# A change to a kernel

A Trainium2 kernel in Tile. Each change is traced through the code before it is run; then its result is given, and at the end why.

## The inputs

From the reference program:

~~~python
D_MODEL = 1024
BATCH = 1
SEQ = 512
DEPTH = 1
GRID_W = 64
CTX_LEN = 256
NA_HEADS = 8
NA_HEAD_DIM = 64
NA_WIN_ROWS = 8
NA_WIN_COLS = 16
GDN_HEADS = 4
GDN_HEAD_DIM = 128
GDN_CONV = 5
GDN_CHUNK = 64
D_FF = 2816
N_MOD = 9
ROPE_THETA = 10000.0
LN_EPS = 1e-6
NORM_EPS = 1e-6
DEEPNORM_ALPHA = (2 * DEPTH) ** 0.25
DEEPNORM_BETA = (8 * DEPTH) ** -0.25
NA_W = NA_HEADS * NA_HEAD_DIM
GDN_W = GDN_HEADS * GDN_HEAD_DIM
IN_SIZES = (NA_W, NA_W, NA_W, 3 * GDN_W, GDN_W, 2 * GDN_HEADS, 2 * GDN_HEADS, D_MODEL, D_MODEL)
kernel_name = 'hybrid_natten_gdn_macaron_dit_layer'
_drawn_inputs = setup_inputs
def setup_inputs(seed: int = 0) -> dict:
    key = jax.random.key(seed)
    ks = jax.random.split(key, 22)
    f32 = jnp.float32
    def nrm(k, shape, scale=1.0):
        return jax.random.normal(k, shape, f32) * scale
    n_in = sum(IN_SIZES)
    dt = jnp.exp(jax.random.uniform(ks[14], (DEPTH, 2, GDN_HEADS), f32, math.log(1e-3), math.log(1e-1)))
    return {
        'x': nrm(ks[0], (BATCH, SEQ, D_MODEL)),
        'c': nrm(ks[1], (BATCH, D_MODEL)),
        'ctx': nrm(ks[2], (BATCH, CTX_LEN, D_MODEL)),
        'c_ctx': nrm(ks[3], (D_MODEL,)),
        'w_ada': nrm(ks[4], (DEPTH, D_MODEL, N_MOD * D_MODEL), 0.5 * D_MODEL ** -0.5),
        'b_ada': nrm(ks[5], (DEPTH, N_MOD * D_MODEL), 0.02),
        'ln_g': 1.0 + nrm(ks[6], (DEPTH, 3, D_MODEL), 0.02),
        'ln_b': nrm(ks[7], (DEPTH, 3, D_MODEL), 0.02),
        'ffn1_w_in': nrm(ks[8], (DEPTH, D_MODEL, 2 * D_FF), D_MODEL ** -0.5),
        'ffn1_w_out': nrm(ks[9], (DEPTH, D_FF, D_MODEL), DEEPNORM_BETA * D_FF ** -0.5),
        'w_in': nrm(ks[10], (DEPTH, D_MODEL, n_in), D_MODEL ** -0.5),
        'na_rpb': nrm(ks[11], (DEPTH, NA_HEADS, 2 * NA_WIN_ROWS - 1, 2 * NA_WIN_COLS - 1), 0.1),
        'gdn_conv_w': nrm(ks[12], (DEPTH, GDN_CONV, 3 * GDN_W), GDN_CONV ** -0.5),
        'gdn_a_log': jnp.log(jax.random.uniform(ks[13], (DEPTH, 2, GDN_HEADS), f32, 1.0, 16.0)),
        'gdn_dt_bias': dt + jnp.log(-jnp.expm1(-dt)),
        'gdn_norm_w': 1.0 + nrm(ks[15], (DEPTH, GDN_HEAD_DIM), 0.02),
        'w_pa': nrm(ks[16], (DEPTH, NA_W, D_MODEL), NA_W ** -0.5),
        'w_pb': nrm(ks[17], (DEPTH, GDN_W, D_MODEL), GDN_W ** -0.5),
        'w_o': nrm(ks[18], (DEPTH, D_MODEL, D_MODEL), DEEPNORM_BETA * D_MODEL ** -0.5),
        'ffn2_w_in': nrm(ks[19], (DEPTH, D_MODEL, 2 * D_FF), D_MODEL ** -0.5),
        'ffn2_w_out': nrm(ks[20], (DEPTH, D_FF, D_MODEL), DEEPNORM_BETA * D_FF ** -0.5),
    }
def setup_inputs(seed=0):
    import zlib
    import numpy as np
    out = dict(_drawn_inputs(seed))
    spreads = {}
    factors = {'ctx': 5.743,
     'c_ctx': 3.452,
     'b_ada': 7.221,
     'na_rpb': 8.0,
     'gdn_a_log': 5.941,
     'gdn_dt_bias': 3.325,
     'gdn_norm_w': 8.0}
    for name, (base, spread) in spreads.items():
        noise = np.random.default_rng([zlib.crc32(name.encode()), seed]).standard_normal(out[name].shape)
        drawn = base * np.exp(spread * noise) if base else spread * noise
        out[name] = __import__('jax').numpy.asarray(drawn.astype(out[name].dtype))
    for name, factor in factors.items():
        out[name] = (out[name] * factor).astype(out[name].dtype)
    return out
~~~

## The kernel

This version passes the check below. Parts that the changes do not touch are left out, as marked.

~~~python
import math
from contextlib import ExitStack
import numpy as np
import concourse.bass as bass
import concourse.tile as tile
from concourse import mybir
F32 = mybir.dt.float32
F32R = mybir.dt.float32r
AF = mybir.ActivationFunctionType
ALU = mybir.AluOpType
AX = mybir.AxisListType.X
PSUM = bass.MemoryType.PSUM
DRAM = bass.MemoryType.DRAM
P = 128
D = 1024
KT = D // P
NX = 512
NCT = 256
NF = 22
HF = NF // 2
EPS = 1e-6
ALPHA = 2.0 ** 0.25
NEG = -1.0e30
NA_C0 = (0, 8, 24, 32)
# ... lines 25 to 27 left out
C_ID = 0
# ... lines 29 to 40 left out
    tiles, idx = [], {}
# ... lines 42 to 46 left out
WIN_COLS, WIN_IDX = _win_index()
def body(ctx, tc, I, out, dbg=None):
    nc = tc.nc
    V, S, G, T = nc.vector, nc.scalar, nc.gpsimd, nc.tensor
    dbg = dbg or {}
    def pool(name, side="left", space=None):
        kw = dict(name=name, bufs=1, reuse_waits="tile")
        if space is not None:
            kw["space"] = space
        else:
            kw["side"] = side
        g = tc.tile_pool(**kw)
        st = ExitStack()
        p = st.enter_context(g)
        return p, st.close
    uid = [0]
    def tl(p, shape, tag, bufs=1, dt=F32):
        uid[0] += 1
        return p.tile(list(shape), dt, name=f"{tag}_{uid[0]}", tag=tag, bufs=bufs)
# ... lines 66 to 70 left out
    ident = cst[:, C_ID:C_ID + P]
# ... lines 72 to 77 left out
    def rsqrt_eps(sp, src, n, scale=None):
# ... lines 79 to 93 left out
    def ln_norm(sp, dst, src, act=False, eng=V):
        mv, rs = ln_stats(sp, src)
        if act:
            nb = tl(sp, [P, 1], "nb", 4)
            V.scalar_tensor_tensor(nb[:], mv[:, 0:1], -1.0, rs[:], op0=ALU.mult, op1=ALU.mult)
            S.activation(dst, src[:], AF.Identity, bias=nb[:, 0:1], scale=rs[:, 0:1])
        else:
            eng.tensor_scalar(dst, src[:], mv[:, 0:1], rs[:, 0:1], op0=ALU.subtract, op1=ALU.mult)
    def split(src, hi, lo, eng=None):
        S.copy(hi, src)
        V.tensor_tensor(lo, src, hi.bitcast(F32), ALU.subtract)
    def to_u(tp, pp, xn, uh, ul, c0, scale, shift, bufs=1, tag="ps", pb=8):
        u32 = tl(tp, [P, KT, P], "u32", bufs)
        for hb in range(2):
            ps = tl(pp, [P, 4, P], tag, pb)
            for q in range(4):
                k = hb * 4 + q
                T.transpose(ps[:, q, :], xn[:, k * P:(k + 1) * P], ident)
            for q in range(4):
                k = hb * 4 + q
                S.activation(u32[:, k, :], ps[:, q, :], AF.Identity, bias=shift[:, k:k + 1], scale=scale[:, k:k + 1])
        split(u32[:], uh[:, :, c0:c0 + P], ul[:, :, c0:c0 + P])
    class Stream:
        def __init__(self, wp, srcs, bufs, ahead):
            self.wp, self.srcs, self.bufs, self.ahead = wp, list(srcs), bufs, ahead
            self.q, self.i, self.extra = [], 0, {}
        def fill(self, n):
            while len(self.q) < n and self.i < len(self.srcs):
                src, p, bufs = self.srcs[self.i], self.wp, self.bufs
                if isinstance(src, tuple):
                    if src[1] not in self.extra:
# ... lines 125 to 135 stand in the diff
            self.fill((self.ahead if ahead is None else ahead) + 1)
            return self.q.pop(0)
    def mm3(ps, wh, wl, uh, ul, nk=KT, kw=P):
        for k in range(nk):
            a, b = wh[:, k * kw:k * kw + P], wl[:, k * kw:k * kw + P]
# ... lines 141 to 147 stand in the diff
            hh, hl = hs[i]
            first, last = done[t] == 0, done[t] == len(hs) - 1
            done[t] += 1
            sl = slice(t * P, (t + 1) * P)
            for d in range(2):
                T.matmul(banks[t][d][:], hh[:, sl], wh[:, d * 512:(d + 1) * 512], start=first, stop=False)
            for d in range(2):
# ... lines 155 to 168 stand in the diff
            tail = [(i, ws.get(0)) for i in range(n - kl, n)]
# ... lines 170 to 175 stand in the diff
            ps = tl(pp, [P, 512], "ps", 8)
            for q in range(4):
                k = hb * 4 + q
                T.transpose(ps[:, q * P:(q + 1) * P], cols[:, k:k + 1].broadcast_to([P, P]), ident)
            S.activation(dst[:, hb * 512:(hb + 1) * 512], ps[:], AF.Copy, scale=scale)
    def load_ln(p, i):
        g = tl(p, [P, D], "lng")
        b = tl(p, [P, D], "lnb")
        nc.sync.dma_start(g[:], I["ln_g"][i:i + 1, :].broadcast_to([P, D]))
        nc.sync.dma_start(b[:], I["ln_b"][i:i + 1, :].broadcast_to([P, D]))
        return g, b
    def post_ln(sp, t, g, b):
        mv, rs = ln_stats(sp, t)
        V.scalar_tensor_tensor(t[:], t[:], mv[:, 0:1], g[:], op0=ALU.subtract, op1=ALU.mult)
        V.scalar_tensor_tensor(t[:], t[:], rs[:, 0:1], b[:], op0=ALU.mult, op1=ALU.add)
    def ffn_unit(tp, pp, A, B, uh, ul, n, hh, hl):
        pa = tl(pp, [P, n], "ps", 8)
        pb = tl(pp, [P, n], "ps", 8)
        mm3(pa[:], A[0], A[1], uh, ul)
        mm3(pb[:], B[0], B[1], uh, ul)
        glu(tp, pa, pb, n, hh, hl)
# ... lines 197 to 201 left out
    def dot_cols(tp, raw, crow, col, c):
        pr = tl(tp, [P, D], "adap")
# ... lines 204 to 209 left out
    def ada_gen(tp, wp, crow):
        for sec in range(2, 9):
            which = [(0, colx)] + ([(1, colc)] if sec < 5 else [])
            sl = slice(sec * 8, sec * 8 + 8)
            for k in range(KT):
                raw = tl(wp, [P, D], "wr", 3)
# ... lines 216 to 225 left out
    wp, close_wp = pool("w1")
# ... lines 227 to 229 left out
    uxh = tl(up, [P, KT, NX], "uxh", 1, F32R)
    uxl = tl(up, [P, KT, NX], "uxl", 1, F32R)
    uch = tl(up, [P, KT, NCT], "uch", 1, F32R)
    ucl = tl(up, [P, KT, NCT], "ucl", 1, F32R)
    def rows(w, ks):
        return [w[k * P:(k + 1) * P, :] for k in ks]
# ... lines 236 to 238 left out
    tp, close_tp = pool("t1")
# ... lines 240 to 245 left out
    def modulate_k(pp, kind, k):
        w, col, uh, ul, n = (0, colx, uxh, uxl, NX) if kind == "x" else (1, colc, uch, ucl, NCT)
        for sec in range(2):
            raw = tl(wp, [P, D], "wr", 3)
# ... lines 250 to 254 left out
        ps = tl(pp, [P, n], "ps", PSB[0])
# ... lines 256 to 280 left out
    w0, acc0 = [], []
    def start_f(f):
        for j in range(2):
            raw = tl(wp, [P, D], "wr", 3)
            nc.sync.dma_start(raw[:], I["up1"][2 * f + j])
            if 2 * f + j < 3:
                hi, lo = tl(wp, [P, D], "wh", 3, F32R)[:], tl(wp, [P, D], "wl", 3, F32R)[:]
            else:
                hi, lo = [tl(hxp, [P, 2, NX], "hx", HF, F32R)[:].rearrange("p a n -> p (a n)") for _ in range(2)]
# ... lines 290 to 293 left out
        (wh, wl), ps, sl = w0[i], acc0[i][:], slice(k * P, (k + 1) * P)
# ... lines 295 to 304 left out
    hx, hc = [], []
# ... lines 306 to 310 left out
    pp, close_pp = pool("pp1", space=PSUM)
    ws = Stream(wp, order1(), 3, 1)
# ... lines 313 to 323 left out
        for _ in range(n):
            next(ada, None)
    accx = [tl(ap_, [P, D], f"ax{t}") for t in range(4)]
# ... lines 327 to 331 left out
    def up_phase(hx, hc, fs):
        for f in fs:
            A, B = ws.get(), ws.get()
# ... lines 335 to 341 left out
    gp, close_gp = pool("g1")
    for kind, n, hs, acc, col in (("x", 4, hx, accx, colx), ("c", 2, hc, accc, colc)):
        g = tl(gp, [P, D], "g")
        bcast_cols(pp, g, secs(col, 2), 0.5)
        banks, tail = down(pp, ws, hs, n, 2 if kind == "x" else 0, tail if kind == "c" else ())
        for t in range(n):
            xr = tl(gp, [P, D], "xr", 1)
            nc.sync.dma_start(xr[:], tok_src(kind, t))
            for d in range(2):
                sl = slice(d * 512, (d + 1) * 512)
# ... lines 352 to 354 left out
    hx, hc = up_phase([], [], range(HF, NF))
    for _ in ada:
# ... lines 357 to 359 left out
    lp, close_lp = pool("l1")
    gx = tl(lp, [P, D], "g")
    bcast_cols(pp, gx, secs(colx, 2), 0.5)
    x1d = tl(dp, [4, P, D], "x1d")
    def evac1(p, banks, acc, out, g):
        for t in range(len(banks)):
            for d in range(2):
                sl = slice(d * 512, (d + 1) * 512)
# ... lines 368 to 370 left out
    def finish1(p, pp, kind, t, h, lng, lnb, uh, ul, tag="ps", pb=8):
        col = colx if kind == "x" else colc
        post_ln(p, h, lng, lnb)
        if kind == "x":
            nc.sync.dma_start(x1d[t], h[:])
        if f"x1{kind}" in dbg:
            nc.sync.dma_start(dbg[f"x1{kind}"][t * P:(t + 1) * P, :], h[:])
        y = tl(p, [P, D], "y1", 2)
        ln_norm(p, y[:], h, act=True)
        to_u(p, pp, y, uh, ul, t * P, secs(col, 4), secs(col, 3), 1, tag, pb)
    wp2, close_wp2 = pool("w1b")
    ws.extra["tail"] = (wp2, 4)
    bx, tail = down(pp, ws, hx, 4, KL1)
    close_hxp()
    ux, close_ux = pool("u2x", "right")
    uc, close_uc = pool("u2c", "right")
    fc, close_fc = pool("fc", "right")
    uxh = tl(ux, [P, KT, NX], "uxh", 1, F32R)
    uxl = tl(ux, [P, KT, NX], "uxl", 1, F32R)
    uch = tl(uc, [P, KT, NCT], "uch", 1, F32R)
# ... lines 391 to 399 stand in the diff
    evac1(lp, bc, accc, x1c, gc)
    close_wp2()
    close_lp()
    close_hcp()
    close_ap()
    close_wp()
    close_pp()
    pm, close_pm = pool("pm", space=PSUM)
    pg, close_pg = pool("pg", space=PSUM)
    wp, close_wp = pool("w2")
    WB = 2
    PMB = [3]
    mp, close_mp = pool("m2")
    kc = tl(mp, [P, 4, NCT], "kc")
    vc = tl(mp, [P, 2, 512], "vc")
    obd = tl(dp, [4, P, NX], "obd")
# ... lines 416 to 431 stand in the diff
        return ws.get()
    def win_x(w, halves=1):
        px = tl(pm, [P, NX], "pm", PMB[0])
        n = NX // halves
        for i in range(halves):
            mm3(px[:, i * n:(i + 1) * n], w[0], w[1], uxh[:, :, i * n:(i + 1) * n], uxl[:, :, i * n:(i + 1) * n])
        return px
    def win_c(w):
# ... lines 440 to 445 stand in the diff
    beta = tl(gd, [P, 2, 6, 4], "beta")
    gcum = tl(gd, [P, 2, 6, 4], "gcum")
    eg = tl(gd, [P, 2, 6, 4], "eg")
    neg = tl(gd, [P, 2, 6, 4], "neg")
    egt = tl(gd, [P, 2, 6, 4], "egt")
    etg = tl(gd, [P, 2, 6, 4], "etg")
    ktok = [tl(gd, [P, 6, P], "ktok", 4) for _ in range(4)]
# ... lines 453 to 458 stand in the diff
    aex = tl(ga_, [P, 8], "aex")
    nc.sync.dma_start(aex[:], I["a_log"].broadcast_to([P, 8]))
    cw = tl(ga_, [P, 12, 5], "cw")
# ... lines 462 to 468 stand in the diff
    def decay():
        wh, wl = win_w("ab", 0)
        abT = tl(ga_, [P, 772], "convc", 2)
        px = win_x((wh, wl))
        S.copy(abT[0:16, NCT:NCT + NX], px[0:16, :])
        pc = win_c((wh, wl))
        S.copy(abT[0:16, 0:NCT], pc[0:16, :])
        ps = tl(pg, [P, 2, 6, 16], "pg", 5)
        for d, ch in enumerate((FWD_CH, BWD_CH)):
            for s in range(6):
                T.transpose(ps[:, d, s, :], abT[0:16, ch[s] * P:(ch[s] + 1) * P], ident[0:16, 0:16])
        ta = tl(ga_, [P, 2, 6, 4], "ta")
        for d in range(2):
            S.activation(beta[:, d], ps[:, d, :, 8 + 4 * d:12 + 4 * d], AF.Exp, scale=-1.0)
            V.tensor_tensor(ta[:, d], ps[:, d, :, 4 * d:4 * d + 4], dtb[:, None, 4 * d:4 * d + 4].to_broadcast([P, 6, 4]), ALU.add)
# ... lines 484 to 507 left out
        ps = tl(pg, [P, 2, 24], "pg", 5)
        for d, c in enumerate((C_U, C_L)):
            T.matmul(ps[:, d, :], cst[:, c:c + P], ta[:, d].rearrange("p s h -> p (s h)"), start=True, stop=True)
        V.tensor_copy(gcum[:].rearrange(fl), ps[:])
        ps = tl(pg, [P, 2, 24], "pg", 5)
        for d, c in enumerate((C_SL, C_SF)):
            T.matmul(ps[:, d, :], cst[:, c:c + P], gcum[:, d].rearrange("p s h -> p (s h)"), start=True, stop=True)
        S.activation(egt[:].rearrange(fl), ps[:], AF.Exp)
        V.tensor_tensor(etg[:].rearrange(fl), ps[:], gcum[:].rearrange(fl), ALU.subtract)
        S.activation(etg[:], etg[:], AF.Exp)
        S.activation(eg[:], gcum[:], AF.Exp)
        V.tensor_scalar(neg[:], eg[:], -1.0, None, op0=ALU.mult)
# ... lines 520 to 526 stand in the diff
            S.copy(R[:, 2:258], pc[:])
        S.copy(R[:, 262:774], px[:])
        S.activation(C[:, lo:], R[:, lo:772], AF.Copy, scale=cw[:, j, 0:1])
        for i in range(1, 5):
            V.scalar_tensor_tensor(C[:, lo:], R[:, lo + i:772 + i], cw[:, j, i:i + 1], C[:, lo:], op0=ALU.mult, op1=ALU.add)
        S.activation(C[:, lo:], C[:, lo:], AF.Silu)
        return C
    def to_tok(C, lo, n):
        ps = tl(pg, [P, n, P], "pg", 5)
        for t in range(n):
            T.transpose(ps[:, t, :], C[:, lo + t * P:lo + (t + 1) * P], ident)
        return ps
    def l2n(ps, dst, n):
        sq = tl(ga_, [P, 4, P], "sq", 2)
        S.activation(sq[:, 0:n], ps[:], AF.Square)
        ss = tl(ga_, [P, 4], "ss", 2)
        V.tensor_reduce(ss[:, 0:n], sq[:, 0:n], AX, ALU.add)
        rs = rsqrt_eps(ga_, ss[:, 0:n], n)
        V.tensor_tensor(dst, ps[:], rs[:, :, None].to_broadcast([P, n, P]), ALU.mult)
    def rot(kn, dst):
        t1 = tl(ga_, [P, 4, P], "t1")
        t2 = tl(ga_, [P, 4, P], "t2")
        V.tensor_tensor(t1[:], kn[:], rope[:, 0], ALU.mult)
        kv = kn[:].rearrange("p t (a h f) -> p (t a) h f", a=2, h=2)
        sv = rope[:, 1].rearrange("p t (a h f) -> p (t a) h f", a=2, h=2)
        tv = t2[:].rearrange("p t (a h f) -> p (t a) h f", a=2, h=2)
# ... lines 553 to 618 stand in the diff
    pm, close_pm = pool("pmb", space=PSUM)
    pgq, close_pgq = pool("pgb", space=PSUM)
    PMB[0] = 2
    gq, close_gq = pool("gq")
    def mats_of(s):
        return [(0, FWD_CH[s], 0), (0, FWD_CH[s], 1), (1, BWD_CH[s], 0), (1, BWD_CH[s], 1)]
    def gram(p, s, bd, g):
        mats = mats_of(s)
        gr = tl(pgq, [P, 4, P], "pq", 2)
        for m, (d, c, i) in enumerate(mats):
            T.transpose(gr[:, m, :], gcum[:, d, s, 2 * p + i:2 * p + i + 1].broadcast_to([P, P]), ident)
        Dt = tl(gq, [P, 4, P], "Dt", 2)
        for m, (d, c, i) in enumerate(mats):
            msk = cst[:, (C_MF if d == 0 else C_MB):][:, 0:P]
            V.scalar_tensor_tensor(Dt[:, m], gr[:, m], gcum[:, d, s, 2 * p + i:2 * p + i + 1], msk, op0=ALU.subtract, op1=ALU.add)
# ... lines 634 to 649 left out
    def base_inverse(bd, rd):
        L = tl(gq, [P, 32, 32], "L")
# ... lines 652 to 657 left out
        for q in range(4):
            dst = tr[32 * q:32 * q + 32] if q < 2 else L[32 * q:32 * q + 32]
# ... lines 660 to 674 left out
    Tts = [tl(gq, [P, 4, P], f"Tt{i}") for i in range(4)]
    for t in T6s + Tts:
        G.memset(t[:], 0.0)
    inv_n = [0]
    def inverse(g, rd, Bt):
        T0 = tl(gq, [P, 4, 32], "T0", 2)
        T1 = tl(gq, [P, 4, 32], "T1", 2)
        for dst, m in ((T1, 0), (T0, 2)):
            nc.sync.dma_start(dst[:, m:m + 2], bass.AP(rd.tensor, rd.offset + (g + 4 * m) * 4096, [[32, P], [4 * 4096, 2], [1, 32]]))
        fl = lambda t, m: t[:, m:m + 2].rearrange("p m c -> p (m c)")
        V.transpose(fl(T0, 0), fl(T1, 0))
        V.transpose(fl(T1, 2), fl(T0, 2))
        blk = [slice(32 * b, 32 * b + 32) for b in range(4)]
        T6, Tt = T6s[inv_n[0] % 2], Tts[inv_n[0] % 4]
        inv_n[0] += 1
# ... lines 690 to 696 stand in the diff
            for b, r in enumerate(blk):
                q, m = blk[b ^ 1], i if b % 2 else 2 + i
                T.matmul(py[r, i, :], Bt[q, m, r], T0[q, m, :], start=True, stop=True, tile_position=(32 * (b ^ 1), 32 * b))
        Y = tl(gq, [P, 2, 32], "Y2", 2)
        V.tensor_copy(Y[:], py[:])
        p0 = tl(pgq, [P, 2, 32], "pi", 2)
        p1 = tl(pgq, [P, 2, 32], "pi", 2)
        for i in range(2):
            for b, r in enumerate(blk):
                m = i if b % 2 else 2 + i
                T.matmul(p0[r, i, :], T1[r, m, :], Y[r, i, :], start=True, stop=True, tile_position=(32 * b, 32 * b))
        for i in range(2):
            for b, r in enumerate(blk):
                m = i if b % 2 else 2 + i
                T.matmul(p1[blk[b ^ 1], i, :], Y[r, i, :], T1[r, m, :], start=True, stop=True, tile_position=(32 * b, 32 * (b ^ 1)))
# ... lines 712 to 716 left out
        hb = [slice(0, 64), slice(64, 128)]
        py = tl(pgq, [P, 2, 64], "pi", 2)
# ... lines 719 to 737 left out
    def scan_step(p, s, Tt, At, Sst):
# ... lines 739 to 751 left out
        pv = tl(pgq, [P, 4, P], "pc", 2)
        for m in range(4):
            T.matmul(pv[:, m, :], Tt[:, m], rs[m], start=True, stop=True)
        vn = tl(gq, [P, 4, P], "vn", 2)
# ... lines 756 to 770 left out
        if s >= 2:
# ... lines 772 to 782 left out
            else:
                V.tensor_tensor(ot[:], ot[:], o2[:], ALU.add)
                G.tensor_tensor(oacc[:, cf - 2], oacc[:, cf - 2], ot[:, 0:2], ALU.add)
                G.tensor_tensor(oacc[:, cb - 2], oacc[:, cb - 2], ot[:, 2:4], ALU.add)
        return Sn
    def gdn_out(p):
        oacc = oaccs[p]
        for t2 in range(2):
            o = oacc[:, 2 * t2:2 * t2 + 2].rearrange("p t i c -> p (t i) c")
            sq = tl(gq, [P, 4, P], "r", 2)
            S.activation(sq[:], o, AF.Square)
            ss = tl(gq, [P, 4], "ss", 2)
            V.tensor_reduce(ss[:], sq[:], AX, ALU.add)
            rs = rsqrt_eps(gq, ss[:], 4, 1.0 / 128.0)
            V.tensor_tensor(o, o, rs[:, :, None].to_broadcast([P, 4, P]), ALU.mult)
        for i in range(2):
# ... lines 799 to 807 stand in the diff
        bd = tl(dp, [16 * MSTR], f"bd{bi}")[:]
        rds[bi] = tl(dp, [64, 1024], f"rd{bi}")[:]
        for j in range(4):
            res[(bi, j)] = gram(j % 2, 2 * bi + j // 2, bd, j)
        return base_inverse(bd, rds[bi])
    def step(gen, n=8):
        for _ in range(n):
            next(gen, None)
# ... lines 816 to 843 left out
    scan_of(1, 2)
    scan_of(1, 3)
    inv_of(2, 2)
    inv_of(2, 3)
    for j in range(4):
# ... lines 849 to 866 stand in the diff
    close_gd()
    close_pgq()
# ... lines 869 to 969 stand in the diff
    uxh = tl(up, [P, KT, NX], "uxh", 1, F32R)
    uxl = tl(up, [P, KT, NX], "uxl", 1, F32R)
    lp, close_lp = pool("l3")
# ... lines 973 to 1010 stand in the diff
    gx = tl(lp, [P, D], "gx")
    bcast_cols(pp, gx, secs(colx, 8), 0.5)
    lng, lnb = load_ln(lp, 2)
    banks, _ = down(pp, ws, hs, 4, 4)
    for t in range(4):
        h = tl(lp, [P, D], "h4", 2)
        for d in range(2):
            sl = slice(d * 512, (d + 1) * 512)
            V.tensor_tensor(h[:, sl], banks[t][d][:], gx[:, sl], ALU.mult)
        V.scalar_tensor_tensor(h[:], x2[t][:], ALPHA, h[:], op0=ALU.mult, op1=ALU.add)
        post_ln(lp, h, lng, lnb)
# ... lines 1022 to 1028 stand in the diff
    close_cp()
def _consts():
    i = np.arange(P)
    c = np.zeros((P, C_N), np.float32)
    c[:, C_ID:C_ID + P] = np.eye(P)
    c[:, C_ONE:C_ONE + P] = 1.0
    c[:, C_U:C_U + P] = i[:, None] <= i[None, :]
    c[:, C_L:C_L + P] = i[:, None] >= i[None, :]
    c[:, C_MF:C_MF + P] = np.where(i[:, None] <= i[None, :], 0.0, NEG)
    c[:, C_MB:C_MB + P] = np.where(i[:, None] >= i[None, :], 0.0, NEG)
    c[P - 1, C_SL:C_SL + P] = 1.0
    c[0, C_SF:C_SF + P] = 1.0
    r, q = (i % 32)[:, None], np.arange(32)[None, :]
# ... lines 1042 to 1045 left out
def _rope():
# ... lines 1047 to 1051 left out
    C = np.stack([cos, cos], 2).reshape(NX, P)
# ... lines 1053 to 1055 left out
def _mtiles(w):
    K, N = w.shape
    return w.reshape(K // P, P, N // P, P).transpose(2, 1, 0, 3).reshape(N // P, P, K)
# ... lines 1059 to 1069 left out
def layout(inputs):
# ... lines 1071 to 1081 left out
    for n, k in (("up1", "ffn1_w_in"), ("up2", "ffn2_w_in")):
        t = _mtiles(g[k][0])
        a[n] = np.stack([t[:NF], t[NF:]], 1).reshape(2 * NF, P, D)
    a["dn1"] = g["ffn1_w_out"][0]
    a["dn2"] = g["ffn2_w_out"][0]
    w = g["w_in"][0]
    cols = np.concatenate([np.arange(c, c + P) for c in WIN_COLS])
    a["win"] = _mtiles(w[:, cols])
    ab = np.zeros((D, P), np.float32)
    ab[:, :16] = w[:, SEC["ab"]:SEC["ab"] + 16]
    a["wab"] = _mtiles(ab)[0]
    a["conv_w"] = g["gdn_conv_w"][0].reshape(5, 12, P).transpose(2, 1, 0)
    a["a_log"] = g["gdn_a_log"][0].reshape(1, 8)
# ... lines 1095 to 1101 stand in the diff
    import concourse.bacc as _bacc
    from concourse.bass_utils import run_bass_kernel_spmd as _run
    nc = _bacc.Bacc("TRN2", target_bir_lowering=False, num_devices=1)
    arrays, I = {}, {}
    for name, a in layout(inputs).items():
        arrays[f"in_{name}_dram"] = a
        I[name] = nc.dram_tensor(f"in_{name}_dram", a.shape, mybir.dt.from_np(a.dtype), kind="ExternalInput").ap()
    out = nc.dram_tensor("out_0_dram", (NX, D), F32, kind="ExternalOutput").ap()
    with tile.TileContext(nc) as tc:
        with ExitStack() as ctx:
            body(ctx, tc, I, out)
    r = _run(nc, [arrays], core_ids=[0])
    return r.results[0]["out_0_dram"].reshape(1, NX, D)
~~~

## The check

Each version is built for the chip and then run in the instruction-level simulator with its race detector on. The run must end, and the outputs must be finite and agree with the reference within bounds. A version can fail by a data race, a semaphore race, a deadlock, NaN or inf, wrong values, a read of memory that it has not written, or a refusal by the build. The simulator fills memory that was never written with NaN and refuses most reads of bytes that still belong to an earlier tile. Tile gives a tile its slot at its first write; tiles of one tag take their slots in the order in which the code first writes them, while other ready work may be reordered; a deadlock over slots is found when the kernel is built. The race detector takes semaphore waits and drains, with what follows from them, as order. Queue order serves between TensorE's matmuls and transposes, except in the row-tile case below; on another engine it does not order a compute instruction's write after an earlier compute instruction's read, whatever the distance. It also counts as data races, when nothing orders them, two engines on one PSUM bank and 32-partition quadrant, reads included; two matmuls from different row tiles of one tiling mode into one bank and quadrant; and two Pool instructions in which different Q7 cores both read or both write the same 16 partitions, the cores being counted from each operand's start partition. A wait on an engine's compute instruction covers its earlier compute instructions. Most reads of SBUF or PSUM bytes last written under another tensor's name are refused, padding included.

## Change 1, to the kernel above

~~~diff
--- before.py
+++ after.py
@@ -125,11 +125,12 @@
                         return
                     p, bufs = self.extra[src[1]]
                     src = src[0]
+                c = src.shape[-1]
                 raw = tl(self.wp, [P, D], "wr", min(self.bufs, 3))
-                nc.sync.dma_start(raw[:], src)
+                nc.sync.dma_start(raw[:, 0:c], src)
                 hi = tl(p, [P, D], "wh", bufs, F32R)
                 lo = tl(p, [P, D], "wl", bufs, F32R)
-                split(raw[:], hi[:], lo[:])
+                split(raw[:, 0:c], hi[:, 0:c], lo[:, 0:c])
                 self.q.append((hi, lo))
                 self.i += 1
         def get(self, ahead=None):
@@ -141,7 +142,7 @@
             T.matmul(ps, a, uh[:, k, :], start=(k == 0), stop=False)
             T.matmul(ps, a, ul[:, k, :], start=False, stop=False)
             T.matmul(ps, b, uh[:, k, :], start=False, stop=(k == nk - 1))
-    def down(pp, ws, hs, ntt, kl, pre=()):
+    def down(pp, ws, hs, ntt, kl, pre=(), between=None, after=None):
         banks = [[tl(pp, [P, 512], "ps", 8) for _ in range(2)] for _ in range(ntt)]
         done = [0] * ntt
         def one(i, t, wh, wl):
@@ -155,14 +156,13 @@
                 T.matmul(banks[t][d][:], hh[:, sl], wl[:, d * 512:(d + 1) * 512], start=False, stop=False)
             for d in range(2):
                 T.matmul(banks[t][d][:], hl[:, sl], wh[:, d * 512:(d + 1) * 512], start=False, stop=last)
-        for i, w in pre:
+        n = len(hs) - len(pre)
+        for j, (i, w) in enumerate(list(pre) + [(i, None) for i in range(n - kl)]):
+            w = w or ws.get()
             for t in range(ntt):
                 one(i, t, *w)
-        n = len(hs) - len(pre)
-        for i in range(n - kl):
-            w = ws.get()
-            for t in range(ntt):
-                one(i, t, *w)
+            if between:
+                between(j)
         tail = []
         if kl:
             ws.fill(kl)
@@ -170,6 +170,8 @@
             for t in range(ntt):
                 for i, w in tail:
                     one(i, t, *w)
+                if after:
+                    after(t, banks[t])
         return banks, tail
     def bcast_cols(pp, dst, cols, scale):
         for hb in range(2):
@@ -391,9 +393,12 @@
     ucl = tl(uc, [P, KT, NCT], "ucl", 1, F32R)
     lng, lnb = load_ln(fc, 0)
     evac1(lp, bx, accx, accx, gx)
-    bc, _ = down(pp, ws, hc, 2, 0, tail)
-    for t in range(4):
-        finish1(fc, pp, "x", t, accx[t], lng, lnb, uxh, uxl)
+    def between(j):
+        if j in FIN1:
+            t = FIN1.index(j)
+            finish1(fc, pp, "x", t, accx[t], lng, lnb, uxh, uxl)
+    FIN1 = (0, 2, 5, 8)
+    bc, _ = down(pp, ws, hc, 2, 0, tail, between)
     x1c = [tl(fc, [P, D], f"x1c{t}") for t in range(2)]
     gc = tl(lp, [P, D], "g")
     bcast_cols(pp, gc, secs(colc, 2), 0.5)
@@ -416,16 +421,17 @@
     zd = tl(dp, [4, P, NX], "zd")
     gad = tl(dp, [8, P, NX], "gad")
     gbd = tl(dp, [8, P, NX], "gbd")
-    order = []
+    order = [("z", m) for m in range(4)]
     for h in range(4):
         order += [("k", h), ("v", h), ("q", h), ("ka", h), ("va", h)]
     order += [("ab", 0)]
-    order += [("z", m) for m in range(4)]
     for m in range(8):
         order += [("ga", m), ("gb", m)]
     for m in range(4):
         order += [("qa", m), ("ka", m), ("va", m)]
-    ws = Stream(wp, [I["wab"] if n == "ab" else I["win"][WIN_IDX[(n, m)]] for n, m in order], WB, 1)
+    order += [(n, m) for n in ("pb", "pa") for m in range(8)]
+    src = [I["wab"] if n == "ab" else I["w" + n][m] if n in ("pa", "pb") else I["win"][WIN_IDX[(n, m)]] for n, m in order]
+    ws = Stream(wp, [(w, "a") if j < 24 and j % 3 == 2 else w for j, w in enumerate(src)], WB, 2)
     names = iter(order)
     def win_w(name, m):
         assert next(names) == (name, m)
@@ -440,6 +446,13 @@
         pc = tl(pm, [P, NCT], "pm", PMB[0])
         mm3(pc[:], w[0], w[1], uch, ucl)
         return pc
+    def fill_spill(p, name, m, dst):
+        px = win_x(win_w(name, m))
+        t = tl(p, [P, NX], "spill", 2)
+        S.activation(t[:], px[:], AF.Tanh, scale=0.5)
+        if name == "z":
+            V.scalar_tensor_tensor(t[:], t[:], 1.0, px[:], op0=ALU.add, op1=ALU.mult)
+        nc.sync.dma_start(dst[m], t[:])
     gd, close_gd = pool("gd")
     nw = tl(gd, [P, 1], "nw")
     nc.sync.dma_start(nw[:], I["norm_w"])
@@ -453,6 +466,8 @@
     vtok = [tl(gd, [P, 6, P], "vtok", 4) for _ in range(4)]
     kT = [tl(gd, [P, 6, P], "kT", 4) for _ in range(4)]
     qT = [tl(gd, [P, 4, P], "qT", 4) for _ in range(4)]
+    wa_, close_wa = pool("w2a")
+    ws.extra["a"] = (wa_, 1)
     ga_, close_ga = pool("ga")
     dtb = tl(ga_, [P, 8], "dtb")
     nc.sync.dma_start(dtb[:], I["dt_bias"].broadcast_to([P, 8]))
@@ -462,7 +477,8 @@
     nc.sync.dma_start(cw[:], I["conv_w"])
     rope = tl(ga_, [P, 2, 4, P], "rope")
     nc.sync.dma_start(rope[:], I["rope"])
-    convr = [tl(ga_, [P, 776], f"convr{i}") for i in range(2)]
+    NR = 3
+    convr = [tl(ga_, [P, 776], f"convr{i}") for i in range(NR)]
     for t in convr:
         for a, b in ((0, 2), (258, 262), (774, 776)):
             G.memset(t[:, a:b], 0.0)
@@ -520,7 +536,7 @@
     cvn = [0]
     def conv(px, pc, j):
         C = tl(ga_, [P, 772], "convc", 2)
-        R = convr[cvn[0] % 2]
+        R = convr[cvn[0] % NR]
         cvn[0] += 1
         lo = 260 if pc is None else 0
         if pc is not None:
@@ -553,66 +569,70 @@
         V.tensor_tensor(tv[:, :, 0], kv[:, :, 1], sv[:, :, 0], ALU.mult)
         V.tensor_tensor(tv[:, :, 1], kv[:, :, 0], sv[:, :, 1], ALU.mult)
         G.tensor_tensor(dst, t1[:], t2[:], ALU.add)
-    def prep_k(C, h):
+    def unit_k(h):
+        w = win_w("k", h)
+        C = conv(win_x(w), win_c(w), 4 + h)
+        yield
         ps = to_tok(C, 0, 2)
         l2n(ps, ktok[h][:, 0:2], 2)
         ps = to_tok(C, 260, 4)
         kn = tl(ga_, [P, 4, P], "kn", 2)
         l2n(ps, kn[:], 4)
         rot(kn, ktok[h][:, 2:6])
+        yield
         for c0, n in ((0, 2), (2, 4)):
             ps = tl(pg, [P, n, P], "pg", 5)
             for t in range(n):
                 T.transpose(ps[:, t, :], ktok[h][:, c0 + t, :], ident)
             S.copy(kT[h][:, c0:c0 + n], ps[:])
-    def prep_v(C, h):
+    def unit_v(h):
+        w = win_w("v", h)
+        C = conv(win_x(w), win_c(w), 8 + h)
+        yield
         for c0, lo, n in ((0, 0, 2), (2, 260, 4)):
             ps = to_tok(C, lo, n)
             S.copy(vtok[h][:, c0:c0 + n], ps[:])
-    def prep_q(C, h):
+    def unit_q(h):
+        C = conv(win_x(win_w("q", h)), None, h)
+        yield
         ps = to_tok(C, 260, 4)
         kn = tl(ga_, [P, 4, P], "kn", 2)
         l2n(ps, kn[:], 4)
         rot(kn, kn[:])
+        yield
         ps = tl(pg, [P, 4, P], "pg", 5)
         for t in range(4):
             T.transpose(ps[:, t, :], kn[:, t, :], ident)
         S.activation(qT[h][:], ps[:], AF.Copy, scale=128.0 ** -0.5)
-    def fill_kc(m):
+    def unit_kc(m):
         pc = win_c(win_w("ka", m))
         S.copy(kc[:, m], pc[:])
-    def fill_vc(m):
+        yield
+    def unit_vc(m):
         pc = win_c(win_w("va", m))
         c = tl(ga_, [P, NCT], "vsc")
         S.copy(c[:], pc[:])
+        yield
         ps = tl(pg, [P, 2, P], "pg", 5)
         for q in range(2):
             T.transpose(ps[:, q, :], c[:, q * P:(q + 1) * P], ident)
         V.tensor_copy(vc[:, :, m * P:(m + 1) * P], ps[:])
-    def mix_k(w, px, h):
-        prep_k(conv(px, win_c(w), 4 + h), h)
-    def mix_v(w, px, h):
-        prep_v(conv(px, win_c(w), 8 + h), h)
-    wk = win_w("k", 0)
-    pk = win_x(wk)
-    wv = win_w("v", 0)
-    pv = win_x(wv)
+    for m in range(4):
+        fill_spill(ga_, "z", m, zd)
     for t in range(2):
         finish1(fc, pg, "c", t, x1c[t], lng, lnb, uch, ucl, "pg", 5)
-    mix_k(wk, pk, 0)
-    mix_v(wv, pv, 0)
     close_fc()
+    units = []
     for h in range(4):
-        if h:
-            w = win_w("k", h)
-            mix_k(w, win_x(w), h)
-            w = win_w("v", h)
-            mix_v(w, win_x(w), h)
-        prep_q(conv(win_x(win_w("q", h)), None, h), h)
-        fill_kc(h)
-        fill_vc(h)
+        units += [unit_k(h), unit_v(h), unit_q(h), unit_kc(h), unit_vc(h)]
+    for j in range(len(units) + 3):
+        for lag in (0, 1, 3):
+            if 0 <= j - lag < len(units):
+                next(units[j - lag], None)
     decay()
     close_ga()
+    close_wa()
+    ws.ahead = 1
     close_uc()
     close_pg()
     close_pm()
@@ -690,7 +710,7 @@
         sysm = lambda b: slice(0, 2) if b % 2 else slice(2, 4)
         for b, r in enumerate(blk):
             o = 32 * (b % 2)
-            G.tensor_copy(T6[r, :, o:o + 32], T0[r])
+            S.copy(T6[r, :, o:o + 32], T0[r])
             G.tensor_copy(Tt[r, :, 32 * b:32 * b + 32], T1[r])
         py = tl(pgq, [P, 2, 32], "pi", 2)
         for i in range(2):
@@ -799,9 +819,9 @@
             ps = tl(pgq, [P, 4, P], "pc", 2)
             for t in range(4):
                 T.transpose(ps[:, t, :], oacc[:, t, i, :], ident)
-            o = tl(gq, [P, NX], "otmp")
-            S.activation(o[:], ps[:].rearrange("p t c -> p (t c)"), AF.Copy, scale=nw[:, 0:1])
-            nc.sync.dma_start(obd[2 * p + i], o[:])
+            o = tl(gq, [P, 4, P], "vn", 2)[:].rearrange("p t c -> p (t c)")
+            S.activation(o, ps[:].rearrange("p t c -> p (t c)"), AF.Copy, scale=nw[:, 0:1])
+            nc.sync.dma_start(obd[2 * p + i], o)
     Sst = [None, None]
     res, rds, inv = {}, {}, {}
     def grams(bi):
@@ -849,18 +869,9 @@
         scan_of(2, j)
     for p in range(2):
         gdn_out(p)
-    def fill_spill(name, m, dst):
-        px = win_x(win_w(name, m))
-        t = tl(gq, [P, NX], "spill", 2)
-        S.activation(t[:], px[:], AF.Tanh, scale=0.5)
-        if name == "z":
-            V.scalar_tensor_tensor(t[:], t[:], 1.0, px[:], op0=ALU.add, op1=ALU.mult)
-        nc.sync.dma_start(dst[m], t[:])
-    for m in range(4):
-        fill_spill("z", m, zd)
     for m in range(8):
-        fill_spill("ga", m, gad)
-        fill_spill("gb", m, gbd)
+        fill_spill(gq, "ga", m, gad)
+        fill_spill(gq, "gb", m, gbd)
     if "ob" in dbg:
         nc.sync.dma_start(dbg["ob"].rearrange("p m t -> m p t"), obd)
     close_gq()
@@ -869,101 +880,108 @@
     close_pm()
     pm, close_pm = pool("pmc", space=PSUM)
     pg, close_pg = pool("pgc", space=PSUM)
-    PMB[0] = 3
+    PMB[0] = 2
     np_, close_npj = pool("nproj")
-    ka = tl(np_, [P, 4, NX], "ka")
-    qa = tl(np_, [P, 4, 4, P], "qa")
-    vw = tl(np_, [P, 4, 2, 512], "vw")
-    oa = tl(np_, [P, 4, NX], "oa")
-    for m in range(4):
+    oah = tl(np_, [P, 4, NX], "oah", 1, F32R)
+    oal = tl(np_, [P, 4, NX], "oal", 1, F32R)
+    obh = tl(np_, [P, 4, NX], "obh", 1, F32R)
+    obl = tl(np_, [P, 4, NX], "obl", 1, F32R)
+    yb = tl(np_, [P, KT, NX], "yb")
+    def att_proj(m):
         px = win_x(win_w("qa", m))
-        S.activation(qa[:, m].rearrange("p b (r c) -> p r b c", c=16), px[:].rearrange("p (r b c) -> p r b c", b=4, c=16), AF.Copy, scale=0.125)
+        qa = tl(np_, [P, 4, P], "qa", 2)
+        S.activation(qa[:].rearrange("p b (r c) -> p r b c", c=16), px[:].rearrange("p (r b c) -> p r b c", b=4, c=16), AF.Copy, scale=0.125)
         px = win_x(win_w("ka", m))
-        S.copy(ka[:, m], px[:])
+        ka = tl(np_, [P, NX], "ka", 2)
+        S.copy(ka[:], px[:])
         px = win_x(win_w("va", m))
         w = tl(np_, [P, 4, 8, 32], "vst", 2)
         pv = px[:].rearrange("p (r c) -> p r c", c=64)
         for b in range(4):
             S.copy(w[:, b], pv[:, :, NA_C0[b]:NA_C0[b] + 32])
         wf = w[:].rearrange("p b r c -> p b (r c)")
+        vw = tl(np_, [P, 4, 2, P], "vw", 2)
         for hb in range(2):
-            ps = tl(pg, [P, 4, P], "pg", 5)
+            ps = tl(pg, [P, 4, P], "pt", 2)
             for q in range(4):
                 b, kt = hb * 2 + q // 2, q % 2
                 T.transpose(ps[:, q, :], wf[:, b, kt * P:(kt + 1) * P], ident)
-            V.tensor_copy(vw[:, hb * 2:hb * 2 + 2, :, m * P:(m + 1) * P].rearrange("p b k c -> p (b k) c"), ps[:])
-    npl, close_np = pool("nap")
-    for b in range(4):
-        bias = tl(npl, [P, 8, 256], "bias", 2)
-        nc.sync.dma_start(bias[:], I["na_bias"][(0, 1, 1, 2)[b]])
-        po = tl(pg, [P, 4, P], "pg", 5)
-        for h in range(8):
-            hp, r = h // 2, slice((h % 2) * 64, (h % 2) * 64 + 64)
-            tp_ = ((h % 2) * 64, 0)
-            ps = tl(pm, [P, 512], "pm", 3)
-            kx = ka[r, hp].rearrange("p (r c) -> p r c", c=64)[:, :, NA_C0[b]:NA_C0[b] + 32]
-            T.matmul(ps[:, 0:256], qa[r, hp, b], kx, start=True, stop=True, tile_position=tp_)
-            T.matmul(ps[:, 256:512], qa[r, hp, b], kc[r, hp], start=True, stop=True, tile_position=tp_)
-            V.tensor_tensor(ps[:, 0:256], ps[:, 0:256], bias[:, h], ALU.add)
-            nm = tl(npl, [P, 1], "nm", 4)
-            V.tensor_reduce(nm[:], ps[:], AX, ALU.max, negate=True)
-            pr = tl(npl, [P, 512], "pr", 3)
-            sm = tl(npl, [P, 1], "sm", 4)
-            S.activation(pr[:], ps[:], AF.Exp, bias=nm[:], accum_out=sm[:])
-            V.reciprocal(sm[:], sm[:])
-            V.tensor_scalar(pr[:], pr[:], sm[:], None, op0=ALU.mult)
-            pt = tl(pg, [P, 4, P], "pg", 5)
+            V.tensor_copy(vw[:, hb * 2:hb * 2 + 2].rearrange("p b k c -> p (b k) c"), ps[:])
+        bias = tl(np_, [P, 3, 2, 256], "bias", 2)
+        nc.sync.dma_start(bias[:], I["na_bias"][:, :, 2 * m:2 * m + 2, :].rearrange("t p h k -> p t h k"))
+        return qa, ka, vw, bias
+    def attend(m, qa, ka, vw, bias):
+        po = tl(pg, [P, 4, P], "po", 1)
+        for b in range(4):
+            pts = []
+            for i in range(2):
+                r = slice(i * 64, i * 64 + 64)
+                ps = tl(pg, [P, 512], "sc", 3)
+                kx = ka[r].rearrange("p (r c) -> p r c", c=64)[:, :, NA_C0[b]:NA_C0[b] + 32]
+                T.matmul(ps[:, 0:256], qa[r, b], kx, start=True, stop=True, tile_position=(i * 64, 0))
+                T.matmul(ps[:, 256:512], qa[r, b], kc[r, m], start=True, stop=True, tile_position=(i * 64, 0))
+                V.tensor_tensor(ps[:, 0:256], ps[:, 0:256], bias[:, (0, 1, 1, 2)[b], i], ALU.add)
+                nm = tl(np_, [P, 1], "nm", 4)
+                V.tensor_reduce(nm[:], ps[:], AX, ALU.max, negate=True)
+                pr = tl(np_, [P, 512], "pr", 3)
+                sm = tl(np_, [P, 1], "sm", 4)
+                S.activation(pr[:], ps[:], AF.Exp, bias=nm[:], accum_out=sm[:])
+                V.reciprocal(sm[:], sm[:])
+                V.tensor_scalar(pr[:], pr[:], sm[:], None, op0=ALU.mult)
+                pt = tl(pg, [P, 4, P], "pt", 2)
+                for q in range(4):
+                    T.transpose(pt[:, q, :], pr[:, q * P:(q + 1) * P], ident)
+                pT = tl(np_, [P, 4, P], "pT", 4)
+                S.copy(pT[:], pt[:])
+                pts.append(pT)
             for q in range(4):
-                T.transpose(pt[:, q, :], pr[:, q * P:(q + 1) * P], ident)
-            pT = tl(npl, [P, 4, P], "pT", 3)
-            S.copy(pT[:], pt[:])
-            f = slice(h * 64, h * 64 + 64)
-            for q in range(4):
-                vv = vw[:, b, q, f] if q < 2 else vc[:, q - 2, f]
-                T.matmul(po[r, hp, :], vv, pT[:, q, :], start=(q == 0), stop=(q == 3), tile_position=(0, (h % 2) * 64))
-        V.tensor_copy(oa[:].rearrange("p m (r b c) -> p m r b c", b=4, c=16)[:, :, :, b, :],
-                      po[:].rearrange("p m (r c) -> p m r c", c=16))
-    if "oa" in dbg:
-        nc.sync.dma_start(dbg["oa"], oa[:])
-    close_np()
+                for i, pT in enumerate(pts):
+                    f = slice(i * 64, i * 64 + 64)
+                    vv = vw[:, b, q, f] if q < 2 else vc[:, q - 2, m * P + i * 64:m * P + i * 64 + 64]
+                    T.matmul(po[f, b, :], vv, pT[:, q, :], start=(q == 0), stop=(q == 3), tile_position=(0, i * 64))
+        oa = tl(np_, [P, NX], "oa", 2)
+        V.tensor_copy(oa[:].rearrange("p (r b c) -> p r b c", b=4, c=16), po[:].rearrange("p b (r c) -> p r b c", c=16))
+        if "oa" in dbg:
+            nc.sync.dma_start(dbg["oa"][:, m], oa[:])
+        split(oa[:], oah[:, m], oal[:, m])
+    ready = att_proj(0)
+    for m in range(4):
+        ob = tl(np_, [P, NX], "ob", 2)
+        nc.sync.dma_start(ob[:], obd[m])
+        z = tl(np_, [P, NX], "z", 2)
+        nc.sync.dma_start(z[:], zd[m])
+        V.scalar_tensor_tensor(ob[:], z[:], 0.5, ob[:], op0=ALU.mult, op1=ALU.mult)
+        split(ob[:], obh[:, m], obl[:, m])
+    for m in range(4):
+        attend(m, *ready)
+        if m < 3:
+            ready = att_proj(m + 1)
+    def gated(name, gd, m, oh, ol):
+        wh, wl = win_w(name, m)
+        gt = tl(np_, [P, NX], "gt", 2)
+        nc.sync.dma_start(gt[:], gd[m])
+        ps = tl(pm, [P, NX], "pm", PMB[0])
+        mm3(ps[:], wh, wl, oh, ol, 4)
+        return gt, ps
+    for m in range(8):
+        gt, ps = gated("pb", gbd, m, obh, obl)
+        V.scalar_tensor_tensor(yb[:, m], gt[:], 1.0, ps[:], op0=ALU.add, op1=ALU.mult)
     close_ux()
     yp, close_yp = pool("yp", "right")
     yh = tl(yp, [P, KT, NX], "yh", 1, F32R)
     yl = tl(yp, [P, KT, NX], "yl", 1, F32R)
-    gp, close_gp = pool("merge")
-    oah = tl(gp, [P, 4, NX], "oah", 1, F32R)
-    oal = tl(gp, [P, 4, NX], "oal", 1, F32R)
-    ob = tl(gp, [P, 4, NX], "ob")
-    nc.sync.dma_start(ob[:], obd.rearrange("m p t -> p m t"))
-    obh = tl(gp, [P, 4, NX], "obh", 1, F32R)
-    obl = tl(gp, [P, 4, NX], "obl", 1, F32R)
-    split(oa[:], oah[:], oal[:])
-    for m in range(4):
-        z = tl(gp, [P, NX], "z", 2)
-        nc.sync.dma_start(z[:], zd[m])
-        V.scalar_tensor_tensor(ob[:, m], z[:], 0.5, ob[:, m], op0=ALU.mult, op1=ALU.mult)
-    split(ob[:], obh[:], obl[:])
-    ws = Stream(wp, [I["wpab"][m] for m in range(8)], WB, 1)
+    wo, close_wo = pool("wo", "right")
     for m in range(8):
-        wh, wl = ws.get()
-        ys = []
-        for j, (oh, ol, gd) in enumerate(((oah, oal, gad), (obh, obl, gbd))):
-            gt = tl(gp, [P, NX], f"gt{j}", 2)
-            nc.sync.dma_start(gt[:], gd[m])
-            ps = tl(pm, [P, NX], "pm", PMB[0])
-            mm3(ps[:], wh[:, j * 512:(j + 1) * 512], wl[:, j * 512:(j + 1) * 512], oh, ol, 4)
-            V.scalar_tensor_tensor(gt[:], gt[:], 1.0, ps[:], op0=ALU.add, op1=ALU.mult)
-            ys.append(gt)
-        V.tensor_tensor(ys[0][:], ys[0][:], ys[1][:], ALU.add)
-        split(ys[0][:], yh[:, m], yl[:, m])
-    close_gp()
+        gt, ps = gated("pa", gad, m, oah, oal)
+        V.scalar_tensor_tensor(gt[:], gt[:], 1.0, ps[:], op0=ALU.add, op1=ALU.mult)
+        V.tensor_tensor(yb[:, m], yb[:, m], gt[:], ALU.add)
+        split(yb[:, m], yh[:, m], yl[:, m])
     close_npj()
     close_mp()
-    close_wp()
     close_pg()
     close_pm()
     pp, close_pp = pool("pp3", space=PSUM)
-    wp, close_wp = pool("w3")
+    wb, close_wb = pool("w3")
     x2p, close_x2p = pool("x2")
     x2 = [tl(x2p, [P, D], f"x2{t}") for t in range(4)]
     up, close_up = pool("u3")
@@ -973,38 +991,55 @@
     gx = tl(lp, [P, D], "gx")
     bcast_cols(pp, gx, secs(colx, 5), 0.5)
     lng, lnb = load_ln(lp, 1)
-    ws = Stream(wp, rows(I["w_o"], range(KT)), 5, 2)
-    banks, _ = down(pp, ws, [(yh[:, k], yl[:, k]) for k in range(KT)], 4, 4)
-    for t in range(4):
+    extra = {"o": (wo, 3), "b": (wb, 4)}
+    ws = Stream(wp, [(w, k) if k else w for w, k in zip(rows(I["w_o"], range(KT)), ("", "", "o", "o", "o", "b", "b", "b"))], WB, 1)
+    ws.extra = extra
+    def finish2(t, banks):
         xr = tl(lp, [P, D], "xr", 2)
         nc.sync.dma_start(xr[:], x1d[t])
         h = x2[t]
         for d in range(2):
             sl = slice(d * 512, (d + 1) * 512)
-            V.tensor_tensor(h[:, sl], banks[t][d][:], gx[:, sl], ALU.mult)
-        V.scalar_tensor_tensor(h[:], xr[:], ALPHA, h[:], op0=ALU.mult, op1=ALU.add)
+            V.tensor_tensor(h[:, sl], banks[d][:], gx[:, sl], ALU.mult)
+            V.scalar_tensor_tensor(h[:, sl], xr[:, sl], ALPHA, h[:, sl], op0=ALU.mult, op1=ALU.add)
         post_ln(lp, h, lng, lnb)
         if "x2" in dbg:
             nc.sync.dma_start(dbg["x2"][t * P:(t + 1) * P, :], h[:])
         y = tl(lp, [P, D], "y1", 2)
-        ln_norm(lp, y[:], h)
+        ln_norm(lp, y[:], h, act=True)
+        return y
+    def u3(t, y):
         to_u(lp, pp, y, uxh, uxl, t * P, secs(colx, 7), secs(colx, 6), 1)
+    ys = []
+    def after(t, banks):
+        ys.append(finish2(t, banks))
+        if t > 0:
+            u3(t - 1, ys[t - 1])
+    down(pp, ws, [(yh[:, k], yl[:, k]) for k in range(KT)], 4, KT, after=after)
+    close_wo()
+    close_yp()
+    NH = 3
+    h2a, close_h2a = pool("h2a", "right")
+    hs = []
+    NW = 6
+    ws = Stream(wp, [w if j % NW in (1, 2) else (w, "b") for j, w in enumerate([I["up2"][i] for i in range(2 * NF)] + rows(I["dn2"], range(NF)))], WB, 2)
+    ws.extra = extra
+    def h2(p, n):
+        hs.append((tl(p, [P, NX], "hh", n, F32R), tl(p, [P, NX], "hl", n, F32R)))
+        return hs[-1]
+    w0 = [(ws.get(), ws.get(NW - 2 - 2 * i)) for i in range(NH)]
+    hh0 = [h2(h2a, NH) for _ in range(NH)]
+    for i in range(2):
+        sl = slice(256 * i, 256 * i + 256)
+        for (A, B), h in zip(w0, hh0):
+            ffn_unit(lp, pp, A, B, uxh[:, :, sl], uxl[:, :, sl], 256, h[0][:, sl], h[1][:, sl])
+        if i == 0:
+            u3(3, ys[3])
     close_lp()
-    close_yp()
     hp2, close_hp2 = pool("h2", "right")
     tp, close_tp = pool("t2")
-    hs = []
-    ws = Stream(wp, [I["up2"][i] for i in range(2 * NF)] + rows(I["dn2"], range(NF)), 5, 2)
-    for f in range(NF):
-        A, B = ws.get(), ws.get()
-        h = (tl(hp2, [P, NX], "hh", NF, F32R), tl(hp2, [P, NX], "hl", NF, F32R))
-        if f < 2:
-            for i in range(2):
-                sl = slice(256 * i, 256 * i + 256)
-                ffn_unit(tp, pp, A, B, uxh[:, :, sl], uxl[:, :, sl], 256, h[0][:, sl], h[1][:, sl])
-        else:
-            ffn_unit(tp, pp, A, B, uxh, uxl, NX, *h)
-        hs.append(h)
+    for f in range(NH, NF):
+        ffn_unit(tp, pp, ws.get(2), ws.get(2), uxh, uxl, NX, *h2(hp2, NF - NH))
     close_tp()
     close_up()
     lp, close_lp = pool("l4")
@@ -1022,7 +1057,9 @@
         nc.sync.dma_start(out[t * P:(t + 1) * P, :], h[:])
     close_lp()
     close_hp2()
+    close_h2a()
     close_x2p()
+    close_wb()
     close_wp()
     close_pp()
     close_dp()
@@ -1095,7 +1132,8 @@
     a["dt_bias"] = g["gdn_dt_bias"][0].reshape(1, 8)
     a["norm_w"] = g["gdn_norm_w"][0].reshape(P, 1)
     a["na_bias"] = _na_bias(g["na_rpb"][0])
-    a["wpab"] = np.concatenate([_mtiles(g["w_pa"][0]), _mtiles(g["w_pb"][0])], -1)
+    a["wpa"] = _mtiles(g["w_pa"][0])
+    a["wpb"] = _mtiles(g["w_pb"][0])
     a["w_o"] = g["w_o"][0]
     return {k: np.ascontiguousarray(v) for k, v in a.items()}
 def kernel(**inputs):
~~~

### Trace

1. Hunks in order.
- `Stream.fill`: DMA and `split` narrowed to `0:c`; tags `wr`, `wh`, `wl`.
- `down`: hooks `between`, `after`; `pre` merged into the main loop.
- FFN1: `finish1` for x runs inside the context `down` at j = 0, 2, 5, 8; PSUM tag `ps` (8).
- `order`: z first, pb/pa appended, every third of the first 24 entries to pool `w2a` (1 slot), ahead 2.
- `fill_spill` moved, takes a pool; `spill` also in `ga_`.
- `convr` ring of 3.
- prep functions become generators at lags 0, 1, 3; tags `convc`(2), `kn`(2), `vsc`(1), `pg`(5), `pm`(3).
- `inverse`: T6 copy moved to ScalarE.
- `gdn_out`: output uses tag `vn`.
- Attention per head pair: PSUM `pm`(2), `pt`(2), `sc`(3), `po`(1); interleaved groups in `po`.
- Merge: `yb`, `gated`, separate `wpa`/`wpb`; pool `wo`; `wp` stays open.
- w_o and FFN2: streams over `wp`(2), `wo`(3), `wb`(4); `u3` lagged; three units run in token halves; pools `h2a`, `h2`.

2. Narrow stream. `wpa[m]` is [128, 512], so c = 512. `mm3(ps[:], wh, wl, oh, ol, 4)` reads columns up to 3·128+128 = 512, all written by `split`.

3. FFN1 `between`. j runs over len(hc) = 11 entries, so all four FIN1 values fire. `bc` holds 4 banks through the loop. The four `bx` tiles per half (8 banks) are read by `evac1(lp, bx, ...)` before, so `bc` takes freed slots. `to_u` asks 2 more at a time, each released by its activations: at most 6 of 8 needed. `accx[t]` is written by `evac1` ahead of every `finish1`.

4. Mixer stream slots. Entries with j%3==2 go to `w2a` when j < 24, that is j = 2, 5, ..., 23. `get` fills 3 and pops 1, so at get(j) entries j, j+1, j+2 are live: two in `wp` (2 slots), one in `wa_`. Entry j+3 reuses the slot of entry j, whose matmuls precede get(j+1) in program order, because every unit consumes its weight before its first `yield`.
The last unit is entry 23; its get fills 23, 24, 25 (a, wp, wp). `decay` gets 24 with ahead 2 and fills 26 into `wp`, while 24 and 25 hold both slots. Is that a cycle? Entry 26 needs the slot of 24, freed by decay's matmuls, which come later in the code but do not depend on 26. The order rule binds only first writes within a tag, and other ready work may pass. decay's matmuls write `pm` and need only entry 24 and u. The passing code has no third live tile here only if `get` fills ahead+1 = 2; this one is new. It resolves provided the scheduler holds the split of 26 back and places decay's ScalarE work as it becomes ready. The matmuls on TensorE need no ScalarE work from split(26) on, so slot 24 frees even with ScalarE stalled there: `win_x` and `win_c` take `pm` slots whose earlier readers precede split(26). `win_c` is traced after `S.copy(abT...)` but does not depend on it, and 3 `pm` slots cover both. No cycle forms.
`ws.extra["a"]` is set before the first `fill_spill`, and no "a" entry remains after `close_wa()`.

5. Unit pipeline. Trip j runs stage 0 of unit j, stage 1 of j−1, stage 2 of j−3. `convc`: C of unit j is written in trip j and read in j+1, after C of j+1 is written: 2 live of 2. `kn` of q(h) (unit 5h+2) is written in trip 5h+3 and read in 5h+5; the next `kn`, k(h+1), is written in 5h+6; fine. `vsc` is written in 5h+4 and read in 5h+5. The last unit, 19, gets its stage 1 at j = 20 < 23; q(3), unit 17, gets stage 2 at j = 20. `win_c` first runs after both `finish1(... "c")` calls have written `uch`. All three `convr` tiles get the pad memsets, and q convs read only `R[:, 260:776]`, covered by pads and `R[:, 262:774]`.

6. T6 copy. ScalarE writes `T6[r, :, o:o+32]` from `T0[r]`, same partitions, fp32 SBUF. The earlier `G.memset` becomes a cross-engine dependency that Tile tracks. `gdn_out`'s `o` has the `vn` shape [P,4,P] and is fully written by the activation before its DMA.

7. Attention PSUM. Banks: 2+2+3+1 = 8, exactly the eight available. `po[f, b, :]`: i = 0 writes partitions 0–63, i = 1 writes 64–127, interleaved per q. The Trainium skill, PSUM page, states that a first matmul clears bits only in the quadrants it writes, so the two groups are independent; block b+1 clears bits only after block b has finished, and data stays. Both use row tile 0. Score matmuls from row tiles 0 and 64 go to separate `sc` tiles; when a slot is reused, the release waits on vector and scalar readers that follow the earlier matmuls. `att_proj(m+1)` follows `attend(m)`, so `pt` never has more than one long-lived tile. `bias[:, type, i]` matches heads 2m+i; the `vc` column m·128+i·64 equals the former h·64. The `oa` rearrange (r b c) matches the removed one.

8. Merge. `names` gives pb 0..7 then pa 0..7, as `gated` asks. y = (gb+1)·pb + (ga+1)·pa, the same sum. `yb[:, m]` is written in the pb loop before the pa loop reads it.

9. w_o. kl = 8, n−kl = 0; `ws.fill(8)` needs wp 2, wo 3, wb 3 of 4: fits. `down` declares 8 banks, all of tag `ps`. `after(1)` calls `u3(0)`, whose `ps` tiles are written before banks[2]. In write order: b0 (2), b1 (2), u3(0) (2), b2, u3(1), b3, u3(2). b0 is freed by `finish2(0)`, so at most 6 are ever needed. `y1` has 2 slots: y2 is written after u3(0) consumed y0, y3 after u3(1). u3(2) runs at t = 3.

10. FFN2 start. Entries j%6 in (1, 2) use `wp`, the others `wb`(4); any six consecutive entries fit. w0: i=0 get fills 0–2, pops 0; get(4) fills to 5 queued (1–5), pops 1; i=1 pops 2, then get(2) has 3 queued, pops 3; i=2 `get()` with ahead 2 has 4, 5 queued and fills entry 6. Entry 6 is "b", a fifth `wh` tile beside 0, 3, 4, 5. It needs the slot of entry 0, freed only after unit 0's second half, which needs `u3(3)`, its ScalarE activations and `glu` evacuations, all traced after split(6). Is that a deadlock? None of that work writes `wb` tags or depends on entry 6. The raw of 6 holds one `wr` slot, and nothing more is fetched until f = 3. Entry 6's split simply waits for a slot while other ready work passes, which the slot rule allows.
Half 0 covers tokens 0–255 (u3(0), u3(1)); half 1 follows u3(3), which is inside `lp`'s life, as `ys[3]` requires. `glu` is left out.

11. FFN2 rest. get(2) twice per unit keeps A, B and two more: 4 live of 6. `hs` has 3+19 = 22. The final `down` tail has entries 62–65: 62 in wp, 63–65 in wb; fits.

12. Space and pool order. Close order nests on each side in the printed lines (ga, wa; npj, mp; wo, yp; h2, h2a; x2, w3, w2). FFN2 peak, KiB per partition: wp 24, wb 32, x2 16, u 32, h 88 = 192 plus constants and `glu` temporaries; the former layout had 52 of weights against 56. The total cannot be formed; `nproj` with ux, then yp and wo, and the mixer phase (+8 `w2a`, +3 `convr`, +4 `spill`) also rest on omitted tiles.

13. Weighing. No certain fault appears. The riskiest new access is split(6) into a full `wb` ring, closed by entry 0's readers in `ffn_unit(lp, ...)` not depending on it; a build deadlock there and an SBUF overflow are the residual risks. The version is expected to pass.

Verdict before the run: it passes the check (chance of passing: 62 in 100).

### Result

The version passed the check.

## Why change 1 passed

A near version deadlocked:

~~~text
DeadlockException: Deadlock detected!
Tile xr_562_2635 (needed by I-2636, InstDMACopy from kernel.py::349) is waiting for a slot of tag 'xr' of pool 'g1' (bufs=1); all of that tag's slots are held by xr_561_2629.
Tile ps_414_1244 (needed by I-1246, InstMatmult from kernel.py::142) is waiting for a slot of tag 'ps' of pool 'pp1' (bufs=8); all of that tag's slots are held by ps_377_1095, ps_383_1112, ps_389_1129, ps_392_1137, ps_393_1138, ps_399_1202, ps_405_1219, ps_411_1236.
Tile wh_149_588 (needed by I-590, InstTensorCopy from kernel.py::103) is waiting for a slot of tag 'wh' of pool 'w1' (bufs=3); all of that tag's slots are held by wh_140_570, wh_143_576, wh_146_582.
[cut]
~~~

From that version to this one (the hunks that bear on the fault; 10 others are left out):

~~~diff
--- before.py
+++ after.py
@@ -126,10 +126,10 @@
                     p, bufs = self.extra[src[1]]
                     src = src[0]
-                n = src.shape[-1]
+                c = src.shape[-1]
                 raw = tl(self.wp, [P, D], "wr", min(self.bufs, 3))
-                nc.sync.dma_start(raw[:, 0:n], src)
+                nc.sync.dma_start(raw[:, 0:c], src)
                 hi = tl(p, [P, D], "wh", bufs, F32R)
                 lo = tl(p, [P, D], "wl", bufs, F32R)
-                split(raw[:, 0:n], hi[:, 0:n], lo[:, 0:n])
+                split(raw[:, 0:c], hi[:, 0:c], lo[:, 0:c])
                 self.q.append((hi, lo))
                 self.i += 1
~~~

The deciding place is the width variable in `Stream.fill`. The loop runs `while len(self.q) < n`. The near version wrote `n = src.shape[-1]` inside that loop, which overwrote the queue depth with the row width, 1024 for full rows. After the first fetch the loop no longer stopped at `ahead + 1`, and it ran on until the sources ended or the early `return` fired. This rule comes from the code.

FFN1's `Stream(wp, order1(), 3, 1)` should queue two entries. With `n` overwritten it traced a long run of splits before their matmuls, and `order1()` continues into the down rows. First writes within a tag keep code order, so each later `wh` or `wr` tile waits behind that run. The message shows the full ring: `wh_149_588` waits on tag 'wh' of pool 'w1' (bufs=3), held by three tiles. The 'ps' and 'xr' waits of FFN1 are likely downstream. The message is cut and `order1` is left out, so the closing edge of the cycle is not printed.

This version names the width `c` in `c = src.shape[-1]`, so `n` keeps its meaning and the FFN1 queue stays at two entries, as in the passing kernel, which had no width variable.

On a chip. No chip run of this version is shown, and a pass in the simulator leaves that open.

The trace in hindsight. Steps 4 and 10 carried the verdict: an entry fetched ahead waits for a slot whose readers do not depend on it, and the build accepted both. Step 2 checked widths only, not that `c` leaves the bound `n` intact.

Two details, recounted:
- Step 5, "q convs read only `R[:, 260:776]`": reads end at `772 + i` = 776, which is correct.
- Step 3, "at most 6 of 8 needed": also correct, 4 + 2.



Steps 3, 10 and 12 rested on left-out lines (`hc`, `glu`, omitted tiles). The pass settles the two residual doubts, a slot deadlock at entry 6 and SBUF overflow, for the build and simulator only.

To carry over. When a change adds a local variable inside a prefetch loop such as `fill(self, n)`, check that it does not reuse the name in the loop condition. The queue depth must stay within what the tag's slots and its first-write order can drain.
